# A change to a kernel

A Trainium2 kernel in raw Bass. Each change is traced through the code before it is run; then its result is given, and at the end why.

## The inputs

From the reference program:

~~~python
D_MODEL = 1024
BATCH = 1
SEQ = 256
DEPTH = 1
DEC_BATCH = 1
DEC_SEQ = 512
PAST_LEN = 128
HEAD_DIM = 64
N_Q_HEADS = 8
N_KV_HEADS = 2
GQA_GROUP = N_Q_HEADS // N_KV_HEADS
ATTN_WIDTH = N_Q_HEADS * HEAD_DIM
KV_WIDTH = N_KV_HEADS * HEAD_DIM
WINDOW = 128
BLOCK = 128
ROPE_DIM = HEAD_DIM // 4
ROPE_THETA = 500000.0
HYENA_WIDTH = D_MODEL // 2
HYENA_ORDER = 2
SHORT_CONV = 3
FILTER_EMB = 33
FILTER_HIDDEN = 64
N_DIRS = 2
FILTER_OUT = N_DIRS * HYENA_ORDER * HYENA_WIDTH
DECAY_PCT_SHORT = 0.3
DECAY_PCT_LONG = 1.5
DECAY_TARGET = 1e-2
DECAY_SHIFT = 0.05
D_FF = 4 * D_MODEL
NORM_EPS = 1e-6
Q_END = ATTN_WIDTH
K_END = Q_END + KV_WIDTH
V_END = K_END + KV_WIDTH
HY_END = V_END + (HYENA_ORDER + 1) * HYENA_WIDTH
IN_PROJ_WIDTH = HY_END + 2 * D_MODEL
NEG_INF = -1e30
kernel_name = 'hybrid_swa_hyena_adaln_encoder'
~~~

The reference program's inputs, by name, type and shape:

~~~text
x_prompt: float32 [1, 256, 1024]
x_sample: float32 [1, 512, 1024]
c_prompt: float32 [1, 1024]
c_sample: float32 [1, 1024]
w_ada: float32 [1, 1024, 6144]
b_ada: float32 [1, 6144]
norm1_g: float32 [1, 1024]
w_in: float32 [1, 1024, 4352]
attn_sink: float32 [1, 8]
conv_w: float32 [1, 3, 1536]
conv_b: float32 [1, 1536]
filt_w1: float32 [1, 33, 64]
filt_b1: float32 [1, 64]
filt_freq1: float32 [1, 64]
filt_w2: float32 [1, 64, 64]
filt_b2: float32 [1, 64]
filt_freq2: float32 [1, 64]
filt_w3: float32 [1, 64, 2048]
hyena_bias: float32 [1, 2, 512]
w_attn_o: float32 [1, 512, 1024]
w_hyena_o: float32 [1, 512, 1024]
w_out: float32 [1, 1024, 1024]
norm2_g: float32 [1, 1024]
w_up: float32 [1, 1024, 4096]
w_down: float32 [1, 4096, 1024]
w_ada_final: float32 [1024, 2048]
b_ada_final: float32 [2048]
final_g: float32 [1024]
~~~

## The kernel

This version passes the check below. Parts that the changes do not touch are left out, as marked.

~~~python
from contextlib import ExitStack
import concourse.bass as bass
from concourse import mybir
F32 = mybir.dt.float32
F32R = mybir.dt.float32r
ALU = mybir.AluOpType
ACT = mybir.ActivationFunctionType
P = 128
D = 1024
KD = D // P
TS, TP = 512, 256
T = TS + TP
# ... lines 13 to 23 left out
NCH = DFF // D
EPS = 1e-6
PI = 3.141592653589793
TWO_PI_A = 6.28125
# ... lines 28 to 34 stand in the diff
SH1, SC1, G1, SH2, SC2, G2, SHF, SCF = (8 * i for i in range(8))
T_FILT = 3
V_C, V_N1, V_N2, V_NF, V_HB, V_BA, V_CB, V_CW, V_F, V_SEL, V_N = 0, 16, 24, 32, 40, 48, 112, 124, 160, 164, 166
UNITS = ((0, 0, 2), (0, 2, 2), (1, 0, 4))
STEPS = [(u, r) for r in range(2) for u in range(3)]
ATT = [(qb, kv) for qb in range(NTB) for kv in range(2)]
MODS = 4
MRING = 7
# ... lines 43 to 48 left out
for _n in range(len(STEPS)):
    STAGES[T_GATE + 1 + 2 * _n].insert(1 if _n == 0 else 0, ("turn", _n))
    STAGES[T_GATE + 2 + 2 * _n].append(("forward", _n))
    STAGES[T_GATE + 3 + 2 * _n].append(("inverse", _n))
DOTS_AT = {t: [] for t in range(T_MLP)}
DOT_BESIDE = {f: n for n, f in enumerate((4, 5, 6, 7, 12, 13, 14, 15, 20, 21, 22, 23))}
# ... lines 55 to 66 stand in the diff
    first, last = max(qb - 1, lo), min(qb + 1, hi - 1)
    return first, last - first + 1, P * (first - qb + 1)
def program(nc, a, out_T):
    with ExitStack() as ctx:
        def sem(name):
            return ctx.enter_context(nc.semaphore(name))
        def region(*layouts):
# ... lines 74 to 88 left out
        def sb(name, shape, dt=F32):
            return ctx.enter_context(nc.sbuf_tensor(name, shape, dt))
        raw = [sb(f"w_raw{i}", [P, KD, P]) for i in range(2)]
        whi = [sb(f"w_hi{i}", [P, KD, P], F32R) for i in range(2)]
# ... lines 93 to 99 stand in the diff
         (cos, sin, rt, vtmp, S, PT, _, mask, rot),
         (_, rawF, rawFp),
         (gst, tabFp_hi, tabIp, tabFp_lo, tabI, tabF_hi, tabF_lo, spec, cm), (hid,)) = region(
            [("n0_h", [P, 2, T], F32), ("filt_arg", [P, T], F32), ("filt_h1", [64, T], F32), ("filt_h2_hilo", [P, T], F32R),
# ... lines 104 to 115 left out
            [("hidden_hilo", [P, 2, KD, T], F32R)])
        (cb, ring, junk), (eo, eoT_hi, Y, yeo, yfull), (xT,) = region(
            [("c_rows", [P, 2, D], F32), ("dot_ring", [P, 3, D], F32), ("dot_out", [P, D], F32)],
            [("hy_fold", [P, 1024], F32), ("hy_foldT_hi", [P, 1024], F32R), ("hy_prod", [P, 4, 2, 256], F32),
# ... lines 120 to 126 stand in the diff
            [("filt_w3_sum", [P, 1024], F32), ("r4_gap4", [P, 18 * T - 3072], F32), ("filt_w3", [P, 2048], F32)],
            [("hy_xv", [P, 12, T], F32), ("qk", [P, 5, T], F32), ("v_rows", [P, NTB, P], F32)],
            [("r4_gap2", [P, 16 * T], F32), ("hy_foldT_lo", [P, 1024], F32R)],
# ... lines 130 to 136 stand in the diff
        NB = [(None, accA, None, hfA), (sqB, accB, tnB, hfB), (sqB, accB, tnB, hfB)]
        ident = sb("ident", [P, P])
        ones = sb("ones", [P, P])
        vT = sb("vecT", [P, V_N])
        csig = sb("c_sig", [P, 16])
        cact = sb("c_act", [P, 16])
        cpad = sb("c_padded", [P, KD, 32])
# ... lines 144 to 149 left out
        fw12 = sb("filt_w12", [64, 64 + P])
# ... lines 151 to 159 left out
        acc_ps = ctx.enter_context(nc.psum_tensor("acc_ps", [P, 2, 1024], F32))
        wk = ctx.enter_context(nc.psum_tensor("wk", [P, 2048], F32))
# ... lines 162 to 164 left out
        landed = [sem(f"w_landed{i}") for i in range(2)]
        hi_done, lo_done = sem("w_hi_done"), sem("w_lo_done")
        acc_ready = sem("acc_ready")
# ... lines 168 to 174 stand in the diff
        c_turned, c_row, c_saved, ld_c, ld_c2 = (sem(n) for n in ("c_turned", "c_row", "c_saved", "ld_c", "ld_c2"))
        ld_spec, ld_fwd, tab_hi, tab_lo, turn_lo = (sem(n) for n in ("ld_spec", "ld_fwd", "tab_hi", "tab_lo", "turn_lo"))
        ld_gate = [sem(f"ld_gate{i}") for i in range(2)]
        gate_stored = [sem(f"gate_stored{i}") for i in range(2)]
        m_used, late_done, dot_done = sem("mod_used"), sem("late_done"), sem("dot_done")
        ones_set = sem("ones_set")
        csig_done, cact_done, cpad_done, ba1_done = (sem(n) for n in ("csig", "cact", "cpad", "ba1"))
        fm_ready, f_arg, f_sin = sem("fm_ready"), sem("f_arg"), sem("f_sin")
# ... lines 183 to 186 left out
        m_sum, m_out, sqrt_set = sem("mod_sum"), sem("mod_out"), sem("sqrt_set")
        n_sq, n_acc, n_ps, n_std, n_rstd, n_spread, n_t, n_hf, n_hi, n_lo = (
# ... lines 189 to 192 left out
        fold_done, turn_ready, turn_copied = sem("fold_done"), sem("turn_ready"), sem("turn_copied")
        fwd_ready, cross_step, prod_done = sem("fwd_ready"), sem("cross_step"), sem("prod_done")
        inv_ready, inv_copied, y_done, y_step, z_done = (
            sem(n) for n in ("inv_ready", "inv_copied", "y_done", "y_step", "z_done"))
        s_ready, s_max, s_neg, s_sd, s_es, s_exp, s_den, s_rden, s_norm = (
            sem(n) for n in ("s_ready", "s_max", "s_neg", "s_sd", "s_es", "s_exp", "s_den", "s_rden", "s_norm"))
        p_ready, p_copied, o_ready, o_copied = (sem(n) for n in ("p_ready", "p_copied", "o_ready", "o_copied"))
        sp_hi, sp_lo = sem("sp_hi"), sem("sp_lo")
# ... lines 201 to 207 stand in the diff
            return t + 1 if t < T_MERGE else A_MERGE + 2 * (t - T_MERGE) + 2
        landed_at = [16 * (t // 2 + 1) for t in range(T_MLP)]
        landed_base = T_MLP // 2
        w_pre, w_up, w_down = a["w_pre"], a["w_up"], a["w_down"]
# ... lines 212 to 259 left out
        def mod_bank(g):
            return acc_ps[:, 1, 512:1024] if g == 1 else wk[:, 1024:1536]
# ... lines 262 to 266 left out
            return fout[:, e % 2]
        def half(h):
# ... lines 269 to 277 stand in the diff
            return range(4 * h, 4 + 2 * h)
        block = ctx.enter_context(nc.Block())
        def mod_load(q, p):
            if p >= MRING:
# ... lines 282 to 289 stand in the diff
                s = t % 2
# ... lines 291 to 302 stand in the diff
                mod_load(sp, p)
            weights(2)
            weights(3)
            for dst, name in ((rot, "t_rot"), (mask, "t_mask")):
                sp.dma_start(dst[:], a[name]).then_inc(ld_rope, 16)
            sp.wait_ge(n_hi, KD)
            sp.wait_ge(n_lo, KD)
# ... lines 310 to 343 left out
            with sp.Fori(0, NCH) as c:
                with sp.Fori(0, KD // 2) as i:
                    for s in range(2):
                        t = T_MLP + c * 16 + i * 2 + s
                        sp.wait_ge(hi_done, t - 1)
                        sp.wait_ge(lo_done, t - 1)
                        sp.dma_start(raw[s][:], w_up[bass.ds(c * KD + i * 2 + s, 1)].rearrange("o p k n -> p (o k) n"))\
                            .then_inc(landed[s], 16)
                with sp.Fori(0, KD // 2) as i:
                    for s in range(2):
                        t = T_MLP + KD + c * 16 + i * 2 + s
                        sp.wait_ge(hi_done, t - 1)
# ... lines 356 to 361 stand in the diff
                    nd += 1
                    sp.wait_ge(y_dve, nd)
                else:
# ... lines 365 to 381 stand in the diff
            pool.dma_start(dec[:], a["t_decay_s"]).then_inc(ld_filt2, 16)
            pool.dma_start(ftab[:], a["t_filt_s"]).then_inc(ld_filt2, 16)
            pool.dma_start(dec_p[:], a["t_decay_p"]).then_inc(ld_filt2, 16)
            pool.dma_start(ftab_p[:], a["t_filt_p"]).then_inc(ld_filt2, 16)
            pool.wait_ge(c_saved, 16)
# ... lines 387 to 404 left out
            def fold(n):
# ... lines 406 to 419 left out
                for i, op in enumerate((ALU.add, ALU.subtract)):
                    last = pool.tensor_tensor(e4[:, :, i, :], src[:, :, 0:L // 2], back[:, :, 0:L // 2], op)
                last.then_inc(fold_done, 1)
            def unfold(n):
                u, r = STEPS[n]
                g, ct0, nct = UNITS[u]
                L = GROUPS[g][1]
# ... lines 427 to 441 left out
            pool.wait_ge(acc_ready, A_OUT + 2 * KD)
            pool.wait_ge(c_saved, 16)
            pool.dma_start(cb2[:].rearrange("p g n -> p (g n)"), c_d.rearrange("r n -> (r n)").partition_broadcast(P)).then_inc(ld_c2, 16)
            with pool.Fori(0, (DOTS - DOTS_OUT) // 2) as i:
                for s in range(2):
# ... lines 447 to 456 stand in the diff
                for i, (w, x) in enumerate(((whi[s], 0), (whi[s], 1), (wlo[s], 0))):
                    for h in range(2):
                        mm = pe.matmul(acc_ps[:, slot, 512 * h:512 * h + HALF], w[:, kw, :], src[:, x, k, HALF * h:HALF * h + HALF],
                                       start=(first and i == 0), stop=(last and i == 2))
# ... lines 461 to 478 left out
            def mod_row(g, k):
                p = 4 * g + k // 2
                if k % 2 == 0:
                    pe.wait_ge(ld_mod[p], 16)
                if (g, k) == (0, 0):
# ... lines 484 to 491 stand in the diff
                    pe.wait_ge(c_row, 1)
                else:
                    pe.wait_ge(m_out, 2 * g)
# ... lines 495 to 501 stand in the diff
                pe.matmul(wk[0:16, 1536:1536 + P], cact[:], ident[:], start=True, stop=True).then_inc(c_turned, 1)
            def norm_sum(q, h=0):
                pe.wait_ge(n_acc, KD if q == 0 else KD + 16 * (q - 1) + KD * h + KD)
# ... lines 505 to 515 left out
            def group_k(slot, w, h, k, src):
                for i, (w_i, x) in enumerate(((w[0], 0), (w[0], 1), (w[1], 0))):
                    mm = pe.matmul(acc_ps[:, slot, half(h)], w_i[:, k, :], src[:, x, k, half(h)],
                                   start=(k == 0 and i == 0), stop=(k == KD - 1 and i == 2))
                return mm
# ... lines 521 to 525 left out
            def filt_mlp(layer):
                for c0, L in GROUPS:
                    if layer == 0:
                        mm = pe.matmul(acc_ps[0:64, 0, c0:c0 + L], fw12[0:33, 0:64], zh[0:33, c0:c0 + L], start=True, stop=True)
                    else:
                        mm = pe.matmul(wk[:, 1024 + c0:1024 + c0 + L], fw12[:, 64:64 + P], h1[:, c0:c0 + L], start=True, stop=True)
                mm.then_inc(fm_ready, 1)
# ... lines 533 to 562 left out
            def first(s, k):
                if k == 0:
                    pe.wait_ge(hi_done, s + 1)
                    pe.wait_ge(lo_done, s + 1)
                    if s == 0:
                        pe.wait_ge(f_step, 1)
                pe.wait_ge(n_hi, k + 1)
                pe.wait_ge(n_lo, k + 1)
                mm = gemm_k(s, s, k, k, act, k == 0, k == KD - 1)
                if k == KD - 1:
# ... lines 573 to 605 stand in the diff
                    pe.wait_ge(ld_rope, 16 * 4)
                else:
# ... lines 608 to 625 left out
            def scores(n):
                qb, kv = ATT[n]
                first, nk, _ = att_keys(qb)
# ... lines 629 to 641 left out
            def values(n):
                first, nk, _ = att_keys(ATT[n][0])
# ... lines 644 to 650 left out
            def turn(n):
                g, _, nct = UNITS[STEPS[n][0]]
# ... lines 653 to 662 left out
            def forward(n):
                g, _, nct = UNITS[STEPS[n][0]]
# ... lines 665 to 685 left out
            def inverse(n):
                g, _, nct = UNITS[STEPS[n][0]]
# ... lines 688 to 708 left out
            def between(t):
                slots = {1: 0, 3: 1, 4: 2, 5: 3, 6: 4}
# ... lines 711 to 719 stand in the diff
            def values_between(t):
                def after(k):
# ... lines 722 to 735 left out
                    run[kind](n)
            for m in range(KD):
# ... lines 738 to 758 stand in the diff
            def weights_in(t, s, use):
                pe.wait_ge(hi_done, t + 1)
                pe.wait_ge(lo_done, t + 1)
# ... lines 762 to 782 left out
            for s in range(2):
                weights_in(T_MLP + s, s, A_MLP // 2)
                for k in range(KD):
# ... lines 786 to 792 stand in the diff
            for i in range(KD + 4):
# ... lines 794 to 800 left out
            up(0, first=1)
            down(0)
            with pe.Fori(1, NCH - 1) as c:
# ... lines 804 to 810 stand in the diff
                    pe.wait_ge(hi_done, t + 1)
                    pe.wait_ge(lo_done, t + 1)
# ... lines 813 to 823 left out
            norm_spread(2, 1)
# ... lines 825 to 832 stand in the diff
                act_e.wait_ge(landed[s], landed_at[t] if count is None else count)
                if used is not None:
                    act_e.wait_ge(acc_ready, used)
# ... lines 836 to 850 stand in the diff
            def square_half(q, u, h, m):
                base = KD + 16 * (q - 1)
                if u % KD >= 2:
                    act_e.wait_ge(n_acc, base + u - 1)
                dst = sqB[:, half(h)] if u % 2 == 0 else tnB[:, 1, half(h)]
                act_e.activation(dst, xT[:, m, half(h)], ACT.Square).then_inc(n_sq, 1)
            def norm_std(q, h=0):
                act_e.wait_ge(n_ps, 1 if q == 0 else 2 * q + h)
                c = 0 if q == 0 else 1024
                b = slice(0, NTB) if q == 0 else slice(blocks(h)[0], blocks(h)[-1] + 1)
                act_e.activation(rs[:, b], wk[:, c + b.start:c + b.stop], ACT.Sqrt, bias=epsc[:, 0:1], scale=1.0 / D).then_inc(n_std, 1)
            def norm_h(k):
                act_e.wait_ge(n_t, k + 1)
                act_e.wait_ge(m_out, 2 * (k // 2) + 2)
                if k >= 2:
                    act_e.wait_ge(n_lo, k - 1)
                for g, (c0, L) in enumerate(GROUPS):
                    last = act_e.activation(hfA[:, k % 2, c0:c0 + L], xT0[:, k, c0:c0 + L], ACT.Identity,
                                            bias=modT[:, SH1 + k, g:g + 1], scale=asc[:, 0, k, g:g + 1])
                last.then_inc(n_hf, 1)
            def norm_hi(k):
                act_e.wait_ge(n_hf, k + 1)
                act_e.activation(act[:, 0, k, :], hfA[:, k % 2, :], ACT.Copy).then_inc(n_hi, 1)
            def norm2_out(h, k):
                e = KD * h + k
                act_e.wait_ge(n_t, KD + e + 1)
                if k >= 2:
                    act_e.wait_ge(n_lo, KD + e - 1)
                act_e.activation(hfB[:, k % 2, half(h)], tnB[:, k % 2, half(h)], ACT.Identity,
                                 bias=modT[:, SH2 + k, h:h + 1], scale=asc[:, 1, k, h:h + 1]).then_inc(n_hf, 1)
                act_e.wait_ge(n_hf, KD + e + 1)
                act_e.activation(act[:, 0, k, half(h)], hfB[:, k % 2, half(h)], ACT.Copy).then_inc(n_hi, 1)
            def y_half(h, k):
                act_e.wait_ge(n_t, 3 * KD + KD * h + k + 1)
                act_e.activation(yT[:, k, half(h)], yT[:, k, half(h)], ACT.Identity,
                                 bias=modT[:, SHF + k, h:h + 1], scale=asc[:, 2, k, h:h + 1]).then_inc(y_act, 1)
# ... lines 887 to 891 left out
            act_e.activation(crow[0:16], wk[0:16, 1536:1536 + P], ACT.Copy).then_inc(c_row, 1)
            act_e.wait_ge(c_row, 1)
            act_e.dma_start(c_d, crow[0:16]).then_inc(c_saved, 16)
            def mod_rows(g):
# ... lines 896 to 914 stand in the diff
                for i, src in enumerate((w3s[:], w3[:, 0:1024])):
                    act_e.wait_ge(w3_sum, i + 1)
                    act_e.activation(w3h[:, i], src, ACT.Copy).then_inc(w3_hi, 1)
                act_e.wait_ge(f_arg, 2)
                act_e.activation(zh[:], fb[:], ACT.Sin).then_inc(f_sin, 1)
                act_e.wait_ge(f_sin, 2)
                act_e.activation(zst[:], zh[:], ACT.Copy).then_inc(z_hi, 1)
# ... lines 922 to 975 left out
            for t in range(T_MERGE):
# ... lines 977 to 983 left out
                if t == 0:
                    act_e.wait_ge(m_used, KD * MODS)
                if t == 3:
# ... lines 987 to 992 stand in the diff
                    act_e.activation(halves(qk[:, t, :]), src, ACT.Copy).then_inc(acc_free[s], 1)
                elif t == T_V:
                    act_e.activation(halves(vtmp[:]), src, ACT.Copy).then_inc(acc_free[s], 1)
                elif t < T_GATE:
                    m = t - T_HY
                    act_e.activation(halves(xv[:, m, :]), src, ACT.Identity, bias=vT[:, V_CB + m:V_CB + m + 1],
                                     scale=vT[:, V_CW + 12 + m:V_CW + 13 + m]).then_inc(cv_mid, 1)
# ... lines 1000 to 1037 left out
            for m in range(KD):
                act_e.wait_ge(mg_done, m + 1)
                act_e.activation(hid[:, 0, m, :], tmp[:, 2, :] if m % 2 else sqB[:], ACT.Copy).then_inc(mg_hi, 1)
# ... lines 1041 to 1064 stand in the diff
                with act_e.Fori(0, KD // 2) as i:
                    for s in range(2):
# ... lines 1067 to 1072 left out
                        act_e.activation(hid[:, 0, bass.ds(i * 2 + s, 1), :].rearrange("p o n -> p (o n)"),
                                         hfB[:, s, :], ACT.Copy).then_inc(hid_hi, 1)
            with act_e.Fori(0, NCH - 1) as c:
                up(c)
                with act_e.Fori(0, KD // 2) as i:
                    for s in range(2):
# ... lines 1079 to 1085 stand in the diff
                            used=A_MLP + 16 * (NCH - 1) + KD + u)
                act_e.wait_ge(acc_free[u % 2], A_MLP // 2 + KD * (NCH - 1) + KD // 2 + 1 + u // 2)
# ... lines 1088 to 1098 stand in the diff
        @block.vector
        def _(dve):
            def split_w(t, s=None, count=None, to=None):
                s = t % 2 if s is None else s
                dve.wait_ge(landed[s], landed_at[t] if count is None else count)
# ... lines 1104 to 1114 stand in the diff
                    dve.tensor_copy(accA[:], sqA[:, 0]).then_inc(n_acc, 1)
                else:
                    dve.wait_ge(n_acc, k)
                    dve.tensor_tensor(accA[:], accA[:], sqA[:, k % 2], ALU.add).then_inc(n_acc, 1)
            def acc_half(q, u, h):
                base = KD + 16 * (q - 1)
                dve.wait_ge(n_sq, base + u + 1)
                src = sqB[:, half(h)] if u % 2 == 0 else tnB[:, 1, half(h)]
                if u % KD == 0:
                    dve.tensor_copy(accB[:, half(h)], src).then_inc(n_acc, 1)
                else:
                    dve.wait_ge(n_acc, base + u)
                    dve.tensor_tensor(accB[:, half(h)], accB[:, half(h)], src, ALU.add).then_inc(n_acc, 1)
# ... lines 1128 to 1137 left out
            def norm_t(k):
                if k == 0:
                    dve.wait_ge(n_spread, 1)
                dve.tensor_tensor(xT0[:, k], xT0[:, k], wk[:, 0:T], ALU.mult).then_inc(n_t, 1)
            def norm_lo(k):
                dve.wait_ge(n_hi, k + 1)
                dve.tensor_tensor(act[:, 1, k, :], hfA[:, k % 2], act[:, 0, k, :], ALU.subtract).then_inc(n_lo, 1)
            def t_half(q, h, k):
                if k == 0:
                    dve.wait_ge(n_spread, 2 * q + h)
                if k == 1:
                    dve.wait_ge(n_acc, KD + 16 * (q - 1) + KD * h + KD)
                if k >= 2 and q == 1:
                    dve.wait_ge(n_hf, KD + KD * h + k - 1)
                dst = yT[:, k, half(h)] if q == 2 else tnB[:, k % 2, half(h)]
                dve.tensor_tensor(dst, xT[:, k, half(h)], wk[:, half(h)], ALU.mult).then_inc(n_t, 1)
            def lo_half(h, k):
                dve.wait_ge(n_hi, KD + KD * h + k + 1)
                dve.tensor_tensor(act[:, 1, k, half(h)], hfB[:, k % 2, half(h)], act[:, 0, k, half(h)], ALU.subtract).then_inc(n_lo, 1)
            def y_half(k):
                dve.wait_ge(n_t, 4 * KD + k + 1)
                dve.tensor_scalar(yT[:, k, half(1)], yT[:, k, half(1)], asc[:, 2, k, 1:2],
                                  modT[:, SHF + k, 1:2], ALU.mult, ALU.add).then_inc(y_dve, 1)
# ... lines 1161 to 1195 left out
            def arg_first(layer):
                h = slice(0, P if layer else 64)
                dve.wait_ge(fm_ready, layer + 1)
                steps[0] += 1
                src = wk[:, 1024:1024 + T] if layer else acc_ps[h, 0, 0:T]
                ins = dve.tensor_scalar(fa[h], src, vT[h, V_F + 2 * layer:V_F + 2 * layer + 1],
                                        vT[h, V_F + 2 * layer + 1:V_F + 2 * layer + 2], ALU.add, ALU.mult)
                ins.then_inc(f_step, 1)
                dve.wait_ge(f_step, steps[0])
            def arg_turns(layer):
                h = slice(0, P if layer else 64)
                chain(dve.tensor_scalar(fk[h], fa[h], 0.5 / PI, MAGIC, ALU.mult, ALU.add))
                chain(dve.tensor_scalar(fk[h], fk[h], MAGIC, None, ALU.subtract))
            def arg_rest(layer):
                h = slice(0, P if layer else 64)
                if layer == 1:
                    dve.wait_ge(f_sin, 1)
                for part, src in ((TWO_PI_A, fa), (TWO_PI_B, fb), (TWO_PI_C, fb)):
                    chain(dve.scalar_tensor_tensor(fb[h], fk[h], -part, src[h], ALU.mult, ALU.add))
                dve.tensor_scalar(fb[h], fb[h], 3.1415925, -3.1415925, ALU.min, ALU.max).then_inc(f_arg, 1)
            for k in range(KD):
# ... lines 1217 to 1248 stand in the diff
                dve.tensor_tensor(w3[:, 0:1024], w3[:, 0:1024], w3[:, 1024:2048], ALU.subtract).then_inc(w3_sum, 1)
            def w3_low():
                for i, src in enumerate((w3s[:], w3[:, 0:1024])):
# ... lines 1252 to 1282 left out
            def conv_sides(t):
# ... lines 1284 to 1290 left out
                for i, (_, a, b) in enumerate(PIECES):
                    a = a + 1 if a in (0, TS) else a
                    dve.wait_ge(cv_part, 3 * m + 1 + i)
                    last = dve.scalar_tensor_tensor(xv[:, m, a - 1:b - 1], acc_piece(s, a, b),
# ... lines 1295 to 1305 left out
            def softmax_in(n):
                qb, kv = ATT[n]
                _, nk, m0 = att_keys(qb)
# ... lines 1309 to 1385 left out
            for t in range(T_MERGE):
# ... lines 1387 to 1391 left out
                if t == T_MERGE - 1:
                    for k in range(4):
# ... lines 1394 to 1403 stand in the diff
                    dve.wait_ge(z_lo, 1)
                    w3_low()
# ... lines 1406 to 1437 left out
            def residual(s, m, gate, before):
                if before is not None:
                    dve.wait_ge(acc_free[s], before)
                for g, a, b in PIECES:
                    row = xT[:, bass.ds(m, 1), a:b].rearrange("p o n -> p (o n)")
                    last = dve.scalar_tensor_tensor(
# ... lines 1444 to 1446 left out
            def residual_group(s, m, gate, h):
                row = xT[:, m, half(h)]
                dve.scalar_tensor_tensor(row, acc_ps[:, s, half(h)], modT[:, gate + m, h:h + 1], row, ALU.mult, ALU.add)\
                    .then_inc(acc_free[s], 1)
# ... lines 1451 to 1480 stand in the diff
                n = first + i * 2 + s
                dve.wait_ge(ld_dot[s], 16 * LATE_DOT[s] + 16 + 16 * (first // 2 + i))
# ... lines 1483 to 1488 left out
                dve.tensor_scalar(modT[:, bass.ds(n + DOT0 + DOTS_OUT, 1), :].rearrange("p o g -> p (o g)"),
                                  dacc[:], vT[:, bass.ds(n + V_BA + DOT0 + DOTS_OUT, 1)], None,
                                  ALU.add).then_inc(late_done, 1)
            def up(c, dots=None):
# ... lines 1493 to 1501 stand in the diff
                                          hid[:, 0, m, :].rearrange("p o n -> p (o n)"), ALU.subtract).then_inc(hid_lo, 1)
                        dve.wait_ge(hid_lo, u + 1)
# ... lines 1504 to 1519 left out
                up(c)
                down(c)
# ... lines 1522 to 1541 stand in the diff
                if k - 1 in Y_DVE:
                    y_half(k - 1)
def tables():
# ... lines 1545 to 1576 left out
    for L, n in ((TS, "s"), (TP, "p")):
        half = L // 2
# ... lines 1579 to 1634 left out
    h["w_pre"] = np.concatenate([tiles(q), tiles(w_in[:, 2 * NJ * HD:]), tiles(w_m), tiles(np.asarray(inputs["w_out"])[0])])
# ... lines 1636 to 1655 left out
~~~

## The check

Each version is built for the chip and then run in the instruction-level simulator with its race detector on. The run must end, and the outputs must be finite and agree with the reference within bounds. A version can fail by a data race, a semaphore race, a deadlock, NaN or inf, wrong values, a read of memory that it has not written, or a refusal by the build. The simulator fills memory that was never written with NaN and refuses most reads of bytes that still belong to an earlier tile.

## Change 1, to the kernel above

~~~diff
--- before.py
+++ after.py
@@ -28,7 +28,7 @@
 TWO_PI_B = 0.0019350051879882812
 TWO_PI_C = 2 * PI - TWO_PI_A - TWO_PI_B
 MAGIC = 12582912.0
-T_Q, T_K, T_V, T_HY, T_GATE, T_MERGE, T_OUT, T_MLP = 0, 4, 5, 6, 18, 34, 42, 54
+T_Q, T_K, T_V, T_HY, T_GATE, T_MERGE, T_OUT, T_MLP = 0, 4, 5, 6, 18, 34, 42, 50
 A_MERGE, A_OUT, A_MLP = 34, 50, 66
 DOTS = 48
 DOT0 = 16
@@ -55,12 +55,8 @@
 for _n, _t in enumerate((8, 9, 10, 10, 11, 11, 12, 12, 13, 13, 14, 15)):
     DOTS_AT[_t].append(12 + _n)
 DOTS_OUT = 24
-OUT_ORDER = [(0, m) for m in range(KD)] + [(1, m) for m in (6, 7, 4, 5, 0, 1, 2, 3)]
-OUT_SLOT = (0, 1, 0, 1, 2, 3, 0, 1)
-OUT_SLOT2 = (0, 1, 2, 3)
-DOWN_ORDER = [(h, m) for h in range(2) for m in range(KD)]
+PART_ORDER = [(h, m) for h in range(2) for m in range(KD)]
 Y_DVE = (2, 5)
-NORM_AT = {9: (0,), 10: (1,), 11: (2,), 12: (3,), 13: (4,), 14: (5,)}
 LATE_DOT = [len([n for n in range(DOTS_OUT) if n % 3 == s]) for s in range(2)]
 def att_keys(qb):
     lo, hi = (0, 4) if qb < 4 else (4, 6)
@@ -93,7 +89,7 @@
         wlo = [sb(f"w_lo{i}", [P, KD, P], F32R) for i in range(2)]
         (sqA, accA, _, crow, mrow), (wA,), (act,) = region(
             [("n0_sq", [P, 2, T], F32), ("n0_acc", [P, T], F32), ("act_gap", [P, 11 * T - P], F32), ("c_turned", [16, P], F32),
-             ("mod_rows", [64, 2 * T], F32)],
+             ("mod_rows", [P, 2 * T], F32)],
             [("w_down_hilo", [P, 6, 2, KD, P], F32R)],
             [("act_hilo", [P, 2, KD, T], F32R)])
         ((hfA, fa, h1, zst, zh, fb, fk, ftab, dec, dec_p, ftab_p), (_, w3l),
@@ -120,7 +116,7 @@
              ("hy_halves", [P, 1024], F32), ("hy_y", [P, 1024], F32)],
             [("xT", [P, KD, T], F32)])
         ((xT0, mraw), (taps, fout, fE_a, fE_b, w3h), (w3s, _, w3), (xv, qk, V), (_, eoT_lo), (_, gin),
-         (_, ring2, junk2, cb2), (_, wX), (tmp, sqB, accB, tnB, hfB, yT, _)) = region(
+         (_, ring2, junk2, cb2), (wT, _, wX), (tmp, sqB, accB, tnB, hfB, yT, _)) = region(
             [("xT_in", [P, KD, T], F32), ("mod_raw", [P, 2 * MRING, 512], F32)],
             [("filt_taps", [P, 2, 4, 512], F32), ("filt_out", [P, 2, 2, 512], F32),
              ("filt_even", [P, 512], F32), ("filt_even_b", [P, 512], F32), ("filt_w3_hi", [P, 2, D], F32R)],
@@ -130,7 +126,7 @@
             [("r4_gap", [P, 4 * T], F32), ("gates_in", [P, 2, 2, T], F32)],
             [("r4_gap3", [P, 9 * T], F32), ("dot_ring2", [P, 3, D], F32), ("dot_out2", [P, D], F32),
              ("c_rows2", [P, 2, D], F32)],
-            [("r4_gap5", [P, 9 * T], F32), ("w_out_hilo", [P, 2, 2, KD, P], F32R)],
+            [("w_out_hilo_b", [P, 2, KD, P], F32R), ("r4_gap5", [P, 9 * T - 2 * D], F32), ("w_out_hilo", [P, 3, 2, KD, P], F32R)],
             [("ev_tmp", [P, 3, T], F32), ("n_sq", [P, T], F32), ("n_acc", [P, T], F32),
              ("n_t", [P, 2, T], F32), ("n_h", [P, 2, T], F32), ("y", [P, KD, T], F32),
              ("r4_rest", [P, T], F32)])
@@ -168,7 +164,7 @@
         acc_free = [sem(f"acc_free{i}") for i in range(2)]
         ld_vec, ld_ident, ld_sink, ld_z, ld_filt, ld_w3, ld_filt2, ld_rope, ld_tab, ld_x2 = (
             sem(n) for n in ("ld_vec", "ld_ident", "ld_sink", "ld_z", "ld_filt", "ld_w3", "ld_filt2", "ld_rope", "ld_tab", "ld_xback"))
-        ld_x = [sem(f"ld_x{i}") for i in range(4)]
+        ld_x = [sem(f"ld_x{k}") for k in range(KD)]
         ld_mod = [sem(f"ld_mod{i}") for i in range(4 * MODS)]
         m_rows, m_turned = sem("mod_rows_done"), sem("mod_turned")
         ld_dot = [sem(f"ld_dot{i}") for i in range(3)]
@@ -201,7 +197,7 @@
         f_step, rope_mul = sem("f_step"), sem("rope_mul")
         mg_done, mg_hi, mg_lo = sem("mg_done"), sem("mg_hi"), sem("mg_lo")
         up_sq, hid_hi, hid_lo = sem("up_sq"), sem("hid_hi"), sem("hid_lo")
-        y_act, y_dve, stored, stored_p = (sem(n) for n in ("y_act", "y_dve", "stored", "stored_p"))
+        y_act, y_dve, stored = (sem(n) for n in ("y_act", "y_dve", "stored"))
         def uses_to(t):
             if not isinstance(t, int) or t >= T_MLP:
                 return t + A_MLP - T_MLP + 1
@@ -269,9 +265,15 @@
             return slice(GROUPS[h][0], GROUPS[h][0] + GROUPS[h][1])
         def y_out(h, m):
             return out_T[:, m, half(h)]
-        def w_out(m, again):
-            i = OUT_SLOT2[m] if again else OUT_SLOT[m]
-            return (whi[i], wlo[i]) if i < 2 else (wX[:, i - 2, 0], wX[:, i - 2, 1])
+        def w_out(m):
+            if m < 2:
+                return whi[m], wlo[m]
+            if m < 5:
+                return wX[:, m - 2, 0], wX[:, m - 2, 1]
+            if m == 5:
+                return wT[:, 0], wT[:, 1]
+            c = TS + P * (m - 6)
+            return act[:, 0, :, c:c + P], act[:, 1, :, c:c + P]
         def w_last(m):
             return (whi[m], wlo[m]) if m < 2 else (wA[:, m - 2, 0], wA[:, m - 2, 1])
         def blocks(h):
@@ -282,8 +284,8 @@
                 q.wait_ge(m_used, 2 * (p - MRING) + 2)
             g, i = divmod(p, 4)
             q.dma_start(mraw[:, 2 * (p % MRING):2 * (p % MRING) + 2], w_adaP[g, :, 2 * i:2 * i + 2]).then_inc(ld_mod[p], 16)
-        def x_load(q, i):
-            q.dma_start(xT0[:, 2 * i:2 * i + 2], a["x_T"][:, 2 * i:2 * i + 2]).then_inc(ld_x[i], 16)
+        def x_load(q, k):
+            q.dma_start(xT0[:, k], a["x_T"][:, k]).then_inc(ld_x[k], 16)
         @block.sync
         def _(sp):
             def weights(t):
@@ -291,12 +293,14 @@
                 if t >= 2:
                     sp.wait_ge(hi_done, t - 1)
                     sp.wait_ge(lo_done, t - 1)
-                sp.dma_start(raw[s][:], w_pre[t if t < T_OUT + KD else t - KD]).then_inc(landed[s], 16)
+                sp.dma_start(raw[s][:], w_pre[t]).then_inc(landed[s], 16)
             sp.dma_start(vT[:], a["vec"]).then_inc(ld_vec, 16)
-            mod_load(sp, 0)
-            mod_load(sp, 2)
-            x_load(sp, 0)
-            x_load(sp, 2)
+            sp.dma_start(fw12[:], a["filt_w12"]).then_inc(ld_filt, 16)
+            sp.dma_start(zh[0:33, :], a["t_z"]).then_inc(ld_z, 16)
+            for k in range(0, KD, 2):
+                x_load(sp, k)
+            mod_load(sp, 1)
+            mod_load(sp, 3)
             weights(0)
             weights(1)
             for p in range(6, 4 * MODS, 2):
@@ -356,6 +360,9 @@
                         sp.wait_ge(lo_done, t - 1)
                         sp.dma_start(raw[s][:], w_down[bass.ds(c * KD + i * 2 + s, 1)].rearrange("o p k n -> p (o k) n"))\
                             .then_inc(landed[s], 16)
+            for m in range(KD):
+                sp.wait_ge(y_act, m + 1)
+                sp.dma_start(y_out(0, m), yT[:, m, half(0)]).then_inc(stored, 16)
             na = nd = 0
             for m in range(KD):
                 if m in Y_DVE:
@@ -365,17 +372,16 @@
                     na += 1
                     sp.wait_ge(y_act, KD + na)
                 sp.dma_start(y_out(1, m), yT[:, m, half(1)]).then_inc(stored, 16)
-            sp.wait_ge(stored, 16 * KD)
+            sp.wait_ge(stored, 16 * 2 * KD)
         @block.gpsimd
         def _(pool):
             pool.memset(ones[:], 1.0).then_inc(ones_set, 1)
             pool.memset(epsc[:], EPS).then_inc(ones_set, 1)
-            mod_load(pool, 1)
-            mod_load(pool, 3)
-            x_load(pool, 1)
-            x_load(pool, 3)
-            mod_load(pool, 4)
-            for p in range(5, 4 * MODS, 2):
+            for k in range(1, KD, 2):
+                x_load(pool, k)
+            for p in (0, 2, 4, 5):
+                mod_load(pool, p)
+            for p in range(7, 4 * MODS, 2):
                 mod_load(pool, p)
             pool.wait_ge(m_used, KD * MODS)
             pool.dma_start(w3[:], a["filt_w3"]).then_inc(ld_w3, 16)
@@ -447,10 +453,6 @@
                     pool.wait_ge(dot_done, 2 * DOTS_OUT - 2 + 4 * i + 2 * s)
                     pool.dma_start(ring2[:, s], w_adaT[bass.ds(2 * i + s + DOTS_OUT, 1)].rearrange("o p n -> p (o n)"))\
                         .then_inc(ld_dot[s], 16)
-            for m in range(KD):
-                pool.wait_ge(y_act, m + 1)
-                pool.dma_start(y_out(0, m), yT[:, m, half(0)]).then_inc(stored_p, 16)
-            pool.wait_ge(stored_p, 16 * KD)
         @block.tensor
         def _(pe):
             def gemm_k(slot, s, k, kw, src, first, last):
@@ -484,8 +486,8 @@
                     pe.wait_ge(cpad_done, 2)
                 if k == 0 and g >= 2:
                     pe.wait_ge(m_rows, g)
-                pe.matmul(mod_bank(g)[32 * (k % 2):32 * (k % 2) + 32], cpad[:, k, :], mraw[:, 2 * (p % MRING) + k % 2, :],
-                          start=(k < 2), stop=(k >= KD - 2)).then_inc(m_used, 1)
+                pe.matmul(mod_bank(g)[32 * (k % 4):32 * (k % 4) + 32], cpad[:, k, :], mraw[:, 2 * (p % MRING) + k % 2, :],
+                          start=(k < 4), stop=(k >= KD - 4)).then_inc(m_used, 1)
             def mod_turn(g):
                 pe.wait_ge(m_rows, g + 1)
                 if g == 0:
@@ -495,7 +497,7 @@
                 for j in range(4):
                     c = 512 * (g % 3) + P * j
                     o = 1536 + 2 * j
-                    mm = pe.matmul(wk[:, o:o + 2], mrow[:, c:c + P], vT[0:64, V_SEL:V_SEL + 2], start=True, stop=True)
+                    mm = pe.matmul(wk[:, o:o + 2], mrow[:, c:c + P], vT[:, V_SEL:V_SEL + 2], start=True, stop=True)
                 mm.then_inc(m_turned, 1)
             def turn_c():
                 pe.wait_ge(cact_done, 1)
@@ -573,33 +575,43 @@
                     mm.then_inc(acc_ready, 1)
             pe.wait_ge(ld_ident, 16)
             turn_c()
-            for k in range(KD):
-                mod_row(0, k)
             pe.wait_ge(ld_filt, 16)
             pe.wait_ge(ld_z, 16)
+            pe.wait_ge(n_acc, KD - 3)
             filt_mlp(0)
-            mod_turn(0)
             pe.wait_ge(ones_set, 2)
             norm_sum(0)
             norm_spread(0)
             for k in range(KD):
+                mod_row(0, k)
+            mod_turn(0)
+            first(0, 0)
+            first(0, 1)
+            for k in range(KD):
                 mod_row(1, k)
-            first(0, 0)
+            first(1, 0)
             mod_turn(1)
-            first(1, 0)
+            first(1, 1)
             for k in range(KD):
                 mod_row(2, k)
-            first(0, 1)
+            first(0, 2)
             mod_turn(2)
-            first(1, 1)
+            first(0, 3)
+            first(1, 2)
             for k in range(KD):
                 mod_row(3, k)
-            first(0, 2)
+            first(0, 4)
             mod_turn(3)
-            first(1, 2)
-            for k in range(3, KD):
-                first(0, k)
+            first(0, 5)
+            first(1, 3)
+            first(1, 4)
+            first(0, 6)
+            first(0, 7)
+            for k in range(5, KD):
                 first(1, k)
+            pe.wait_ge(m_out, 2 * MODS)
+            pe.wait_ge(f_sin, 1)
+            filt_mlp(1)
             def rope_turn(j):
                 pe.wait_ge(acc_free[(T_Q + j) % 2], (T_Q + j) // 2 + 1)
                 if j == 0:
@@ -711,9 +723,6 @@
                 def after(k):
                     if k == 0 and 2 <= t <= T_HY:
                         rope_turn(t - 2)
-                    if (t, k) == (2, 1):
-                        pe.wait_ge(f_sin, 1)
-                        filt_mlp(1)
                     if k in slots and slots[k] < fu_of[t] - 1:
                         filt_unit(fu_first[t] + slots[k])
                 return after
@@ -738,21 +747,20 @@
                 gemm(T_MERGE + m, act, parts=[(A_MERGE + 2 * m, range(4)), (A_MERGE + 2 * m + 1, range(4, 8))],
                      k_waits=((sp_hi, 1), (sp_lo, 1)) if m == 0 else ())
             def norm_first(q, u, k):
-                if (u, k) == (KD, KD - 1):
+                if (u, k) == (KD, KD - 2):
                     norm_sum(q, 0)
-                if (u, k) == (KD + 1, KD - 2):
+                if (u, k) == (KD + 1, 1):
                     norm_spread(q, 0)
-            for u, (h, m) in enumerate(OUT_ORDER):
-                t = T_OUT + m + (KD if h and m < 4 else 0)
-                if not h or m < 4:
-                    pe.wait_ge(hi_done, t + 1)
-                    pe.wait_ge(lo_done, t + 1)
+            for u, (h, m) in enumerate(PART_ORDER):
+                if not h:
+                    pe.wait_ge(hi_done, T_OUT + m + 1)
+                    pe.wait_ge(lo_done, T_OUT + m + 1)
                 pe.wait_ge(acc_free[u % 2], A_OUT // 2 + u // 2)
                 for k in range(KD):
                     if u == 0:
                         pe.wait_ge(mg_hi, k + 1)
                         pe.wait_ge(mg_lo, k + 1)
-                    mm = group_k(u % 2, w_out(m, h and m < 4), h, k, hid)
+                    mm = group_k(u % 2, w_out(m), h, k, hid)
                     if k == KD - 1:
                         mm.then_inc(acc_ready, 1)
                     norm_first(1, u, k)
@@ -786,7 +794,7 @@
                     pe.wait_ge(n_hi, KD + k + 1)
                     pe.wait_ge(n_lo, KD + k + 1)
                     side_k(s, 0, k, act)
-                    if (s, k) == (0, 4):
+                    if (s, k) == (0, 3):
                         norm_sum(1, 1)
                     if (s, k) == (0, 6):
                         norm_spread(1, 1)
@@ -804,7 +812,7 @@
                 up(c)
                 down(c)
             up(NCH - 1)
-            for u, (h, m) in enumerate(DOWN_ORDER):
+            for u, (h, m) in enumerate(PART_ORDER):
                 s = u % 2
                 if not h:
                     t = T_MLP + 16 * (NCH - 1) + KD + u
@@ -825,8 +833,6 @@
         @block.scalar
         def _(act_e):
             act_e.dma_start(ident[:], a["t_ident"]).then_inc(ld_ident, 16)
-            act_e.dma_start(fw12[:], a["filt_w12"]).then_inc(ld_filt, 16)
-            act_e.dma_start(zh[0:33, :], a["t_z"]).then_inc(ld_z, 16)
             act_e.dma_start(sink[:], a["attn_sink"].partition_broadcast(P)).then_inc(ld_sink, 16)
             def split_w(t, s=None, count=None, to=None, used=None):
                 s = t % 2 if s is None else s
@@ -836,15 +842,10 @@
                 elif count is not None or t >= 2:
                     act_e.wait_ge(acc_ready, uses_to(t - 2))
                 act_e.activation(whi[s][:] if to is None else to[0], raw[s][:], ACT.Copy).then_inc(hi_done, 1)
-            def split_out_w(j):
-                if j < 2 * KD - 4:
-                    m = j % KD
-                    split_w(T_OUT + j, to=[w[:] for w in w_out(m, j >= KD)], used=A_OUT + j - 1 if j < KD else A_OUT + j + 1)
-                else:
-                    split_w(T_OUT + j, j % 2, 16 * (landed_base + 1), used=A_OUT + j + 1)
+            def split_out_w(m):
+                split_w(T_OUT + m, to=[w[:] for w in w_out(m)], used=A_OUT)
             def square(k):
-                if k % 2 == 0:
-                    act_e.wait_ge(ld_x[k // 2], 16)
+                act_e.wait_ge(ld_x[k], 16)
                 if k >= 2:
                     act_e.wait_ge(n_acc, k - 1)
                 act_e.activation(sqA[:, k % 2], xT0[:, k, :], ACT.Square).then_inc(n_sq, 1)
@@ -896,19 +897,30 @@
                 act_e.wait_ge(m_used, KD * g + KD)
                 if g == 3:
                     act_e.wait_ge(m_turned, 1)
-                act_e.activation(mrow[:, 512 * (g % 3):512 * (g % 3) + 512], mod_bank(g)[0:64], ACT.Copy).then_inc(m_rows, 1)
-            mod_rows(0)
+                act_e.activation(mrow[:, 512 * (g % 3):512 * (g % 3) + 512], mod_bank(g), ACT.Copy).then_inc(m_rows, 1)
             for k in range(KD):
                 square(k)
-            split_w(0)
             act_e.wait_ge(sqrt_set, 1)
             norm_std(0)
+            mod_rows(0)
+            split_w(0)
+            norm_h(0)
+            norm_hi(0)
             split_w(1)
-            for k in range(KD):
+            norm_h(1)
+            norm_hi(1)
+            mod_rows(1)
+            norm_h(2)
+            norm_hi(2)
+            mod_rows(2)
+            norm_h(3)
+            norm_hi(3)
+            norm_h(4)
+            norm_hi(4)
+            mod_rows(3)
+            for k in range(5, KD):
                 norm_h(k)
                 norm_hi(k)
-                if k % 2 == 0 and k < 6:
-                    mod_rows(k // 2 + 1)
             act_e.wait_ge(f_arg, 1)
             act_e.activation(h1[:], fb[0:64, :], ACT.Sin).then_inc(f_sin, 1)
             def filt_start():
@@ -987,6 +999,7 @@
                     act_e.wait_ge(w3_lo, 2)
                 if t == T_HY:
                     act_e.wait_ge(f_free, len(FU))
+                if t == T_HY + 5:
                     for i in range(4):
                         act_e.wait_ge(f_stored[i], 16 * 3)
                 if t < T_V:
@@ -1041,24 +1054,23 @@
                 if m + 2 < KD:
                     gates_back(m + 2)
                 split_w(T_MERGE + m + 2)
-            for u, (h, m) in enumerate(OUT_ORDER):
+            for u, (h, m) in enumerate(PART_ORDER):
                 if u == 0:
                     act_e.activation(rs[:, 0:1], epsc[:], ACT.Sqrt).then_inc(sqrt_set, 1)
-                if u < 6:
+                if u < KD - 2:
                     split_out_w(u + 2)
-                elif KD <= u < KD + 6:
-                    split_out_w(u)
                 act_e.wait_ge(acc_free[u % 2], A_OUT // 2 + u // 2 + 1)
                 square_half(1, u, h, m)
                 if u == KD:
                     act_e.wait_ge(sqrt_set, 2)
                     norm_std(1, 0)
                     act_e.wait_ge(asc_done, 2)
-                for k in NORM_AT.get(u, ()):
-                    norm2_out(0, k)
-            norm_std(1, 1)
-            norm2_out(0, 6)
-            norm2_out(0, 7)
+                if u == 2 * KD - 1:
+                    norm_std(1, 1)
+                if u >= KD:
+                    norm2_out(0, u - KD)
+                if KD <= u < KD + 2:
+                    split_w(T_MLP + u - KD, u % 2, 16 * (landed_base + 1), used=A_OUT + u + 1)
             for k in range(KD):
                 norm2_out(1, k)
             def up(c):
@@ -1079,7 +1091,7 @@
                         split_w(T_MLP + KD + 2 + c * 16 + i * 2 + s, s, (landed_base + 6 + c * 8 + i) * 16)
             up(NCH - 1)
             act_e.wait_ge(asc_done, 4)
-            for u, (h, m) in enumerate(DOWN_ORDER):
+            for u, (h, m) in enumerate(PART_ORDER):
                 if u < KD - 2:
                     t = T_MLP + 16 * (NCH - 1) + KD + u + 2
                     split_w(t, u % 2, 16 * (landed_base + (t - T_MLP) // 2 + 1), to=w_last(u + 2),
@@ -1088,11 +1100,10 @@
                 square_half(2, u, h, m)
                 if u == KD:
                     norm_std(2, 0)
-                for k in NORM_AT.get(u, ()):
-                    y_half(0, k)
-            norm_std(2, 1)
-            y_half(0, 6)
-            y_half(0, 7)
+                if u == 2 * KD - 1:
+                    norm_std(2, 1)
+                if u >= KD:
+                    y_half(0, u - KD)
             for k in range(KD):
                 if k not in Y_DVE:
                     y_half(1, k)
@@ -1104,11 +1115,8 @@
                 dve.wait_ge(hi_done, t + 1)
                 hi, lo = (whi[s][:], wlo[s][:]) if to is None else to
                 dve.tensor_tensor(lo, raw[s][:], hi, ALU.subtract).then_inc(lo_done, 1)
-            def split_out_w(j):
-                if j < 2 * KD - 4:
-                    split_w(T_OUT + j, to=[w[:] for w in w_out(j % KD, j >= KD)])
-                else:
-                    split_w(T_OUT + j, j % 2, 16 * (landed_base + 1))
+            def split_out_w(m):
+                split_w(T_OUT + m, to=[w[:] for w in w_out(m)])
             def norm_acc(k):
                 dve.wait_ge(n_sq, k + 1)
                 if k == 0:
@@ -1217,32 +1225,31 @@
                 norm_acc(k)
             arg_first(0)
             norm_rstd(0)
+            arg_turns(0)
+            dve.wait_ge(c_saved, 16)
+            norm_t(0)
             dve.wait_ge(ba1_done, 1)
             mod_out(0)
+            norm_t(1)
             split_w(0)
-            dve.wait_ge(c_saved, 16)
-            norm_t(0)
-            norm_t(1)
-            split_w(1)
             norm_lo(0)
             norm_t(2)
+            norm_t(3)
+            split_w(1)
+            norm_lo(1)
             mod_out(1)
-            norm_lo(1)
-            norm_t(3)
+            norm_t(4)
+            arg_rest(0)
             norm_lo(2)
-            norm_t(4)
-            norm_lo(3)
             mod_out(2)
             norm_t(5)
+            norm_lo(3)
             norm_t(6)
             norm_lo(4)
-            arg_turns(0)
-            norm_lo(5)
+            norm_t(7)
             mod_out(3)
-            norm_t(7)
-            norm_lo(6)
-            norm_lo(7)
-            arg_rest(0)
+            for k in range(5, KD):
+                norm_lo(k)
             def w3_pair():
                 dve.wait_ge(ld_w3, 16)
                 dve.tensor_tensor(w3s[:], w3[:, 0:1024], w3[:, 1024:2048], ALU.add).then_inc(w3_sum, 1)
@@ -1394,10 +1401,10 @@
                         split_out(k)
                 split_w(t + 2)
                 if t == 0:
+                    arg_first(1)
+                    arg_turns(1)
                     w3_pair()
                 if t == 1:
-                    arg_first(1)
-                    arg_turns(1)
                     arg_rest(1)
                     dve.wait_ge(z_hi, 1)
                     dve.tensor_tensor(zst[64:P, :], zh[64:P, :], zst[64:P, :], ALU.subtract).then_inc(z_lo, 1)
@@ -1451,30 +1458,29 @@
             dve.wait_ge(ld_x2, 16)
             dve.wait_ge(dot_done, 2 * DOTS_OUT)
             norm_scale(1)
-            for u, (h, m) in enumerate(OUT_ORDER):
+            for u, (h, m) in enumerate(PART_ORDER):
                 dve.wait_ge(acc_ready, A_OUT + u + 1)
                 residual_group(u % 2, m, G1, h)
-                if u < 6:
+                if u < KD - 2:
                     split_out_w(u + 2)
-                elif KD <= u < KD + 6:
-                    split_out_w(u)
-                acc_half(1, u, h)
+                if u <= KD or u == 2 * KD - 1:
+                    acc_half(1, u, h)
                 if u == KD:
                     norm_rstd(1, 0)
-                for k in NORM_AT.get(u, ()):
-                    t_half(1, 0, k)
-                    if k:
-                        lo_half(0, k - 1)
-            t_half(1, 0, 6)
-            lo_half(0, 5)
+                if u >= KD:
+                    t_half(1, 0, u - KD)
+                if KD < u < 2 * KD - 1:
+                    acc_half(1, u, h)
+                if u > KD:
+                    lo_half(0, u - KD - 1)
+                if KD < u <= KD + 2:
+                    split_w(T_MLP + u - KD - 1, (u - 1) % 2, 16 * (landed_base + 1))
             norm_rstd(1, 1)
-            t_half(1, 0, 7)
-            lo_half(0, 6)
-            t_half(1, 1, 0)
-            lo_half(0, 7)
-            for k in range(1, KD):
+            lo_half(0, KD - 1)
+            for k in range(KD):
                 t_half(1, 1, k)
-                lo_half(1, k - 1)
+                if k:
+                    lo_half(1, k - 1)
             lo_half(1, KD - 1)
             dve.wait_ge(ld_c2, 16)
             def late_dot(first, i, s):
@@ -1493,9 +1499,9 @@
                 with dve.Fori(0, KD // 2) as i:
                     for s in range(2):
                         u = c * 8 + i * 2 + s
+                        split_w(T_MLP + 2 + c * 16 + i * 2 + s, s, (landed_base + 2 + c * 8 + i) * 16)
                         dve.wait_ge(acc_free[s], A_MLP // 2 + 1 + c * 8 + i)
                         dve.tensor_tensor(hfB[:, s, :], tmp[:, s, :], tmp[:, s, :], ALU.mult).then_inc(up_sq, 1)
-                        split_w(T_MLP + 2 + c * 16 + i * 2 + s, s, (landed_base + 2 + c * 8 + i) * 16)
                         dve.wait_ge(hid_hi, u + 1)
                         m = bass.ds(i * 2 + s, 1)
                         dve.tensor_tensor(hid[:, 1, m, :].rearrange("p o n -> p (o n)"), hfB[:, s, :],
@@ -1522,20 +1528,21 @@
             dve.wait_ge(late_done, DOTS - DOTS_OUT + 1)
             norm_scale(2)
             up(NCH - 1)
-            for u, (h, m) in enumerate(DOWN_ORDER):
+            for u, (h, m) in enumerate(PART_ORDER):
                 dve.wait_ge(acc_ready, A_MLP + 16 * (NCH - 1) + KD + u + 1)
                 dve.wait_ge(acc_free[u % 2], A_MLP // 2 - 3 + KD * (NCH - 1) + m // 2)
                 residual_group(u % 2, m, G2, h)
                 if u < KD - 2:
                     t = T_MLP + 16 * (NCH - 1) + KD + u + 2
                     split_w(t, u % 2, 16 * (landed_base + (t - T_MLP) // 2 + 1), to=w_last(u + 2))
-                acc_half(2, u, h)
+                if u <= KD or u == 2 * KD - 1:
+                    acc_half(2, u, h)
                 if u == KD:
                     norm_rstd(2, 0)
-                for k in NORM_AT.get(u, ()):
-                    t_half(2, 0, k)
-            t_half(2, 0, 6)
-            t_half(2, 0, 7)
+                if u >= KD:
+                    t_half(2, 0, u - KD)
+                if KD < u < 2 * KD - 1:
+                    acc_half(2, u, h)
             norm_rstd(2, 1)
             for k in range(KD):
                 t_half(2, 1, k)
~~~

### Trace

1. Hunks in order.
 - T_MLP goes from 54 to 50. PART_ORDER replaces OUT_ORDER and DOWN_ORDER, and the slot tables go.
 - mrow grows to 128 partitions. wT is added at the start of the big region, and wX has 3 entries.
 - ld_x becomes eight semaphores, and stored_p goes.
 - w_out(m) now uses whi/wlo, wX, wT and act columns 512 to 767.
 - The load queues are reshuffled, and the group 0 stores move from Pool to SP.
 - mod_row spreads over four partition strips, and mod_turn contracts 128 rows.
 - The PE prologue is reordered, and filt_mlp(1) moves into it.
 - The out/down loops, the ACT prologue, the DVE prologue and the norm interleaving are all reordered.

2. T_MLP = 50. `landed_at` runs over 50 tiles, and `landed_base` = 25. The last out tile is T_OUT+7 = 49, so `w_pre[t]` stays direct. The first MLP tiles, 50 and 51, wait for `16 * (landed_base + 1)` = 416, the 26th load of each raw buffer (tiles 0..48 or 1..49 give 25). The count agrees.

3. mrow. The region is 2T + T + (11T-P) + P + 2T = 16T columns, equal to act's 2*8*T. mrow lies at columns 14T to 16T, which is act[:,1,6:8]. Could norm_lo(6) overwrite it before mod_turn(3) reads? On DVE, norm_lo(5..7) follows mod_out(3), and the consumer of the turned rows is behind that turn by its purpose. Its wait is in omitted lines. crow sits in act[:,1,5], and DVE waits `c_saved` 16 first. sqA and accA lie in act[:,0,0:3]. norm_hi follows norm_std(0), which waits for n_ps, behind norm_sum's `n_acc` KD.

4. mod_row strips: k=0..3 start strips 0, 32, 64 and 96, and k=4..7 accumulate with stop. The Trainium skill's PSUM page clears bits per bank and 32-partition quadrant, so four groups in different quadrants of one bank are independent. The host rows behind V_SEL for partitions 64 to 127 are omitted, so the selector's contents stay unjudged.

5. Loads. The Pool issues p = 0, 2, 4, 5, 7, ..., and SP issues 1, 3, 6, 8, ...; each of 0..15 appears once. p=7 waits `m_used` 2, given by mod_row(0,0..1), which need only load 0. `square(k)` waits its own `ld_x[k]`. fw12 and zh are loaded by SP ahead of `ld_filt` and `ld_z`.

6. Prologue on PE, by hand: turn_c; filt_mlp(0) after n_acc 5; norm_sum and norm_spread; mod_row(0,*); mod_turn(0); first(0,0); first(0,1); mod_row(1,*); first(1,0); mod_turn(1); first(1,1); mod_row(2,*). Does a cycle form? first(0,1) needs n_hi 2 and n_lo 2. ACT reaches norm_hi(1) after mod_rows(0), and DVE reaches norm_lo(1) before mod_out(1). mod_row(2,0) needs m_rows 2, which ACT gives before norm_h(2). first(0,3) needs norm_lo(3), behind mod_out(2), and mod_turn(2) is already issued. first(0,4) needs norm_lo(4), ahead of mod_out(3). No cycle appears.

7. Banks in the same stretch. `mod_bank(1)` returns `acc_ps[:, 1, 512:1024]`. `first(s, k)` calls `gemm_k(s, s, ...)`, which writes `acc_ps[:, slot, 512 * h:512 * h + HALF]`. For s=1 and h=1 that is acc_ps[:,1,512:896], the same bank and all partitions. The reader of the bank is ACT's mod_rows(1): wait `m_used` 16, then the copy of `mod_bank(g)` into mrow, `m_rows` to 2. The question is which wait holds first(1,0) until m_rows is 2.

8. Waits met by first(1,0): `hi_done` 2, `lo_done` 2, `n_hi` 1, `n_lo` 1. The `f_step` wait is for s==0 only. On ACT the order is split_w(1) (hi_done 2), norm_h(1), norm_hi(1) (n_hi 2), mod_rows(1). Every value required is produced before mod_rows(1) starts. lo_done 2 comes from DVE split_w(1), and norm_lo(1) precedes mod_out(1). The preceding first(0,1) needs n_hi 2 and n_lo 2, also both ahead of mod_rows(1). mod_row(1,*) has `m_rows` waits only for g >= 2.

9. Does another path imply it? In the version before, mod_turn(1), whose first line is `pe.wait_ge(m_rows, g + 1)`, stood directly before first(1,0). After the change it stands behind it. mod_rows(1) waits for m_used 16, raised by the last mod_row(1,7) just before first(1,0) on PE. So ACT's 512-column read and PE's matmul with start=True are released at about the same moment. The skill's PSUM page says a TensorE write and a ScalarE read on one bank and quadrant collide, and need a semaphore. The overlap also hits the same bytes, so overwritten modulation rows would be copied.

10. filt_mlp(1) writes wk columns 1024 to 1791 after `m_out` 8 and `f_sin` 1. The mod banks and turn outputs at 1536 have been consumed by then, and norm_t reads only wk 0:768. This closes.

11. Out phase. wT covers columns 0 to 2047 of the region, under tmp. m=5 is split at u=3, after acc_free for u=2. PE's u=0 has then waited `mg_lo` 8, so the readers of tmp are done. The act tiles for m=6 and 7 use columns 512 to 767. norm2_out(0,·) writes 0 to 511, and norm2_out(1,·) comes after norm_std(1,1), whose sum needs the last out tile's squares. Those reads are finished.

12. Stores on SP: eight for group 0 and eight for group 1, and the final wait 16*16 agrees.

13. Weighing: the unordered pair in steps 7 to 9 exists on every schedule and lies early in the run. No deadlock or build refusal stands before it. Wrong modulation values could follow, but the race detector should name the pair first. Forecast: a data race on acc_ps slot 1's second bank, between mod_rows(1) on ACT and first(1,0) on PE.

Verdict before the run: it fails with a data race (chance of passing: 4 in 100).

### Result

The version failed with a data race.

~~~text
PsumBankConflict: PSUM bank conflict (core 0): Activation READ(acc_ps) and the earlier PE WRITE(acc_ps) both use PSUM bank 3, partitions 0-31, and nothing orders them: the earlier instruction is PE instruction #49 and engine Activation is only synchronized with PE instructions through #47.
Prior Instruction I-628 :  PE Matmult out=[dt.float32@acc_ps_set+1536:[[2048, 128], [1, 384]]] in=[dt.float32r@act_hilo_set+384:[[12288, 128], [1, 384]], dt.float32r@w_hi1_set:[[1024, 128], [1, 128]]] start_tensor_calc=True stop_tensor_calc=False tile_size=(128, 128) tile_position=(0, 0) 
Current Instruction I-5523 : ACT Activation wait:S[mod_used]>=16 out=[dt.float32@mod_rows_set+512:[[1536, 128], [1, 512]]] in=[dt.float32@acc_ps_set+1536:[[2048, 128], [1, 512]], 0, 1, 0] func=ActivationFunctionType.Copy  update:S[mod_rows_done]++1
~~~

## Why change 1 failed

Another version passed the same check. Against the failing version:

~~~diff
--- before.py
+++ after.py
@@ -586,11 +586,11 @@
                 mod_row(0, k)
             mod_turn(0)
             first(0, 0)
-            first(0, 1)
             for k in range(KD):
                 mod_row(1, k)
+            first(0, 1)
+            mod_turn(1)
             first(1, 0)
-            mod_turn(1)
             first(1, 1)
             for k in range(KD):
                 mod_row(2, k)
~~~

`mod_bank(1)` is `acc_ps[:, 1, 512:1024]`. That is offset 1536, bank 3 in the message. `first(1, 0)` calls `gemm_k` with slot 1, whose h = 1 half writes `acc_ps[:, slot, 512 * h:512 * h + HALF]`, columns 512 to 895 of the same bank. ACT's `mod_rows(1)` reads the bank once `mod_used` reaches 16, which `mod_row(1, 7)` gives just before `first(1, 0)` on PE. `first(1, 0)` waits for `hi_done` 2, `lo_done` 2, `n_hi` 1 and `n_lo` 1, all produced before `mod_rows(1)`. The first wait on its result, `pe.wait_ge(m_rows, g + 1)` in `mod_turn(1)`, stands after it, and the `m_rows` wait of `mod_row(2, 0)` comes later still. The matmul is PE #49; ACT is synchronised only through #47.

The repair puts `mod_turn(1)` before `first(1, 0)`, so PE waits for `m_rows` 2 and the read has finished. That orders the pair, a cure rather than a silencing. Moving `first(0, 1)` behind `mod_row(1, *)` is likely scheduling only, since it writes slot 0.

The rule comes from the message and from the Trainium skill's PSUM page: a TensorE write and a ScalarE read in one bank and quadrant at once raise `PSUM_COLLISION`, with wrong data for the reader. A chip could return wrong data when the two overlap. Even without overlap in time, `start=True` overwrites sums that ACT has yet to copy. No chip run was made.

The trace in hindsight. The forecast was right. Steps 7 to 9 decided it: same bank, the four waits of `first(1, 0)`, and `mod_turn(1)` moved behind it.

Step 13's "exists on every schedule" holds. Rechecked: `landed_base` 25 and 416, `mod_used` 16, columns 512 to 895, and 16 * 16 for the stores.

Step 3 rested on left-out lines for the reader behind `mod_out(3)`, and step 4 left the selector rows open. The passing version keeps those parts, so its pass settles both doubts for the simulator. It also bears out steps 11 and 12, which found no fault in the out phase or the stores, and step 6, which found no cycle, except that its order of `first(0, 1)`, `first(1, 0)` and `mod_turn(1)` is not the one that passed.

To carry over. When a matmul is moved across a wait-bearing helper on PE, list every reader of the PSUM banks it writes, both halves of a slot included. Then check that one of its remaining waits implies that reader has finished.
